# A change to a kernel

A Trainium2 kernel in raw Bass. Each change is traced through the code before it is run; then its result is given, and at the end why.

## The inputs

From the reference program:

~~~python
D_MODEL = 1024
BATCH = 1
SEQ = 256
DEPTH = 1
DEC_BATCH = 1
DEC_SEQ = 1024
PAST_LEN = 128
ATTN_HEADS = 8
ATTN_KV_HEADS = 2
HEAD_DIM = 64
ATTN_Q_WIDTH = ATTN_HEADS * HEAD_DIM
ATTN_KV_WIDTH = ATTN_KV_HEADS * HEAD_DIM
WINDOW = 128
ATTN_BLOCK = 128
NUM_BUCKETS = 32
MAX_DISTANCE = 128
GMLP_WIDTH = 512
GMLP_GROUPS = 4
GMLP_CHUNK = 128
SSD_INNER = 1024
SSD_HEAD_DIM = 64
SSD_HEADS = SSD_INNER // SSD_HEAD_DIM
SSD_GROUPS = 2
SSD_STATE = 128
SSD_CONV = 3
SSD_CHUNK = 128
SSD_XBC = SSD_INNER + 2 * SSD_GROUPS * SSD_STATE
N_DIR = 2
N_BRANCH = 3
FF_DIM = 4 * D_MODEL
EPS = 1e-6
NEG_INF = -1e30
IN_WIDTHS = (ATTN_Q_WIDTH, ATTN_KV_WIDTH, ATTN_KV_WIDTH, GMLP_WIDTH, GMLP_WIDTH,
             SSD_INNER, SSD_XBC, N_DIR * SSD_HEADS, N_BRANCH * D_MODEL)
IN_PROJ = sum(IN_WIDTHS)
kernel_name = 'hybrid_bidir_encoder'
~~~

The reference program's inputs, by name, type and shape:

~~~text
x_prompt: float32 [1, 256, 1024]
x_sample: float32 [1, 1024, 1024]
rel_bias: float32 [32, 8]
norm_mix_g: float32 [1, 1024]
w_in: float32 [1, 1024, 7456]
q_norm_g: float32 [1, 64]
k_norm_g: float32 [1, 64]
attn_sink: float32 [1, 8]
gmlp_ln_g: float32 [1, 512]
gmlp_ln_b: float32 [1, 512]
w_spatial: float32 [1, 4, 128, 128]
b_spatial: float32 [1, 4, 128]
conv_w: float32 [1, 3, 1536]
conv_b: float32 [1, 1536]
dt_bias: float32 [1, 2, 16]
a_log: float32 [1, 2, 16]
d_skip: float32 [1, 16]
ssd_norm_g: float32 [1, 1024]
w_up_attn: float32 [1, 512, 1024]
w_up_gmlp: float32 [1, 512, 1024]
w_up_ssd: float32 [1, 1024, 1024]
w_out: float32 [1, 1024, 1024]
norm_ff_g: float32 [1, 1024]
w_ff1: float32 [1, 1024, 4096]
w_ff2: float32 [1, 4096, 1024]
~~~

## The kernel

This version passes the check below. Parts that the changes do not touch are left out, as marked.

~~~python
from contextlib import ExitStack, contextmanager
import numpy as np
import concourse.bass as bass
from concourse import mybir
ALU = mybir.AluOpType
ACT = mybir.ActivationFunctionType
AX = mybir.AxisListType
F32 = mybir.dt.float32
F32R = mybir.dt.float32r
P = 128
D = 1024
SEQ_P, SEQ_S = 256, 1024
T = SEQ_P + SEQ_S
# ... lines 14 to 20 left out
FF = 4 * D
TPAD = T + 2 * P
_, C_K, _, _, _, C_Z, C_XBC, C_DT, C_GATE = np.cumsum(
    [0, 512, 128, 128, 512, 512, 1024, 1536, 32]).tolist()
IN_PROJ = C_GATE + 3 * D
N_QKV, N_UV, N_XBC, N_Z, N_GATE = 6, 8, 12, 8, 24
# ... lines 27 to 39 left out
GROUPS = ((0, 512), (512, 512), (1024, 256))
NG = len(GROUPS)
# ... lines 42 to 73 left out
def stage_semaphores(nc):
    used = []
    def sem(name):
        used.append(nc.alloc_semaphore(name=name))
        return used[-1]
# ... lines 79 to 85 left out
        ws = WeightStream(ctx, nc, lasting, a["w_tiles"])
# ... lines 87 to 103 left out
def three_products(pe, out, w_hi, w_lo, x_hi, x_lo, first, last):
    pe.matmul(out, w_hi, x_hi, start=first, stop=False)
    pe.matmul(out, w_lo, x_hi, start=False, stop=False)
    return pe.matmul(out, w_hi, x_lo, start=False, stop=last)
class WeightStream:
# ... lines 109 to 111 left out
        self.raw, self.hi, self.lo = sb("raw"), sb("hi", F32R), sb("lo", F32R)
# ... lines 113 to 115 left out
    def load(self, sp, s, n):
        if not (isinstance(n, int) and n < 2):
            sp.wait_ge(self.split_done, n - 1)
        src = self.tiles[n] if isinstance(n, int) else self.tiles[bass.ds(n, 1)].rearrange("o p c -> p (o c)")
        sp.dma_start(self.raw[:, s].rearrange("p k f -> p (k f)"), src).then_inc(self.raw_in[s], 16)
    def high_half(self, act, s, n):
        act.wait_ge(self.raw_in[s], n * 8 + (16 - 8 * s))
        act.activation(self.hi[:, s], self.raw[:, s], ACT.Identity).then_inc(self.hi_done, 1)
    def low_half(self, dve, s, n):
        dve.wait_ge(self.hi_done, n + 1)
        dve.tensor_tensor(self.lo[:, s], self.raw[:, s], self.hi[:, s].bitcast(F32),
                          ALU.subtract).then_inc(self.split_done, 1)
class Root:
# ... lines 129 to 134 left out
    def squares(self, act, g, ks=range(KD)):
        t0, n = GROUPS[g]
        for k in ks:
# ... lines 138 to 141 left out
            act.activation(to, self.x[:, k, t0:t0 + n], ACT.Square).then_inc(self.squared, 1)
    def add(self, dve, g, ks=range(1, KD)):
        t0, n = GROUPS[g]
# ... lines 145 to 152 left out
        t0, n = GROUPS[g]
# ... lines 154 to 165 left out
def project(nc, a, scratch, consts, ws, xn, bias, root, late, sem):
    xn_hi, xn_lo = xn
    masks, norm_g = consts["masks"], consts["norm_g"]
    with ExitStack() as ctx:
        def sb(name, shape, dt=F32):
# ... lines 171 to 185 left out
        rows, grown = squares[0:32], (x_T[0:32, 7], x_T[0:32, 6])
# ... lines 187 to 190 left out
        acc = ctx.enter_context(nc.psum_tensor("acc", [P, 3, 512], F32))
        aux = ctx.enter_context(nc.psum_tensor("aux", [P, 1536], F32))
# ... lines 193 to 210 left out
        curved = sem("uv_curved")
# ... lines 212 to 236 left out
        with nc.Block() as block:
            @block.sync
            def _(sp):
                sp.dma_start(norm_g[:], a["norm_g"]).then_inc(gain_in, 16)
                ws.load(sp, 0, 0)
                for i, (g, lo, hi) in enumerate(PIECES):
                    t0, n = GROUPS[g]
                    sp.dma_start(x_T[:, lo:hi, t0:t0 + n], a["x_T"][:, lo:hi, t0:t0 + n]).then_inc(x_in[i], 16)
# ... lines 245 to 268 left out
                def store_rows(d):
                    sp.wait_ge(rows_read, d + 1)
                    sp.dma_start(scratch["ac"][:, d].rearrange("c h t -> h c t"),
                                 rows[16 * d:16 * d + 16, d].rearrange("h (c t) -> h c t", c=NT)).then_inc(rows_stored, 16)
# ... lines 273 to 275 left out
                for f in range(F_UV, F_XBC):
                    if f > F_UV:
                        ws.load(sp, f % 2, f + 4)
                    sp.wait_ge(curved, f - F_UV + 1)
# ... lines 280 to 305 left out
                for at, (lo, hi) in enumerate(((0, END[1][1]), END[2])):
                    sp.wait_ge(xbc_ready, N_XBC + 1 + at)
                    sp.dma_start(xbc_T[N_XBC - 1, :, lo:hi], x_T[:, 1, lo:hi]).then_inc(stored[1], 16)
# ... lines 309 to 405 left out
            def _(act):
# ... lines 407 to 421 left out
                def round_qk(f):
# ... lines 423 to 425 left out
                    act.activation(qk_hi[:], x_T[:, qk_slot[f % 3]], ACT.Identity).then_inc(qk_high, 1)
                def square(f):
                    act.wait_ge(evacuated, 3 * f + 3)
                    if f >= 2:
                        act.wait_ge(qk_ready, f - 1)
                    act.activation(squares[:, f % 2], x_T[:, qk_slot[f % 3]], ACT.Square).then_inc(squared, 1)
# ... lines 432 to 442 left out
                for g, (t0, n) in enumerate(GROUPS):
                    act.wait_ge(dt_full, g + 1)
                    act.activation(dt_T[:, t0:t0 + n], aux[:, t0:t0 + n], ACT.Identity).then_inc(dt_copied, 1)
# ... lines 446 to 456 left out
                def copy_rows(d):
# ... lines 458 to 464 left out
                    act.activation(rows[:, d], aux[0:32, 0:T], ACT.Identity).then_inc(rows_read, 1)
                for f in range(F_UV, F_XBC):
# ... lines 467 to 469 left out
                    act.activation(x_T[:, f % 2], x_T[:, f % 2], ACT.Gelu_apprx_tanh).then_inc(curved, 1)
# ... lines 471 to 477 left out
                    if f == 12:
                        act.wait_ge(sums_full, 1)
                        for d in range(2):
# ... lines 481 to 483 left out
                            act.activation(scan[:, :, S_SUM, 16 * d:16 * d + 16],
                                           sums_of[:, d, 1].rearrange("p (c h) -> p c h", c=NT), ACT.Identity).then_inc(sums_exp, 1)
# ... lines 486 to 497 left out
                for i, (lo, hi) in enumerate(END):
                    act.wait_ge(end_done, i + 1)
                    act.activation(x_T[:, 1, lo:hi], x_T[:, 1, lo:hi], ACT.Silu).then_inc(xbc_ready, 1)
            @block.vector
            def _(dve):
                def lower_x(g, ks=range(KD)):
                    t0, n = GROUPS[g]
                    for k in ks:
                        dve.wait_ge(x_high, g * KD + k + 1)
                        dve.scalar_tensor_tensor(xn_lo[:, k, t0:t0 + n], x_T[:, k, t0:t0 + n], norm_g[:, 0, k:k + 1],
                                                 xn_hi[:, k, t0:t0 + n].bitcast(F32), ALU.mult, ALU.subtract).then_inc(x_low, 1)
                def evacuate(out, tile, g):
                    t0, n = GROUPS[g]
                    src = aux[:, t0:t0 + n] if isinstance(tile, int) and tile == 1 else acc[:, g, 0:n]
                    dve.wait_ge(acc_full, tile * 3 + (g + 1))
                    dve.tensor_tensor(out[:, t0:t0 + n], src, root[:, t0:t0 + n], ALU.mult).then_inc(evacuated, 1)
                def normalise(f):
# ... lines 515 to 521 left out
                    dve.tensor_tensor(qk_lo[:], slot, qk_hi[:].bitcast(F32), ALU.subtract).then_inc(qk_low, 1)
# ... lines 523 to 561 left out
                def dt_end():
# ... lines 563 to 566 left out
                    dve.scalar_tensor_tensor(dt_e[:], dt_u[:], -1.0, dt_e[:], ALU.add, ALU.subtract).then_inc(dt_chain, 1)
# ... lines 568 to 572 left out
                    dve.tensor_tensor(scan[:, :, S_DT], dt_in[:], dt_e[:], ALU.subtract).then_inc(dt_chain, 1)
# ... lines 574 to 586 left out
                for f in range(2, F_XBC):
# ... lines 588 to 599 left out
                    for g in range(NG):
# ... lines 601 to 622 left out
                def conv(s, j, split):
                    raw, out = conv_raw[:, s], x_T[:, s]
                    dve.wait_ge(conv_done, j * 2 + 2)
                    for g in range(NG):
                        evacuate(raw, j + F_XBC, g)
# ... lines 628 to 634 left out
                    dve.tensor_scalar(out, raw, taps[:, s, 1:2], taps[:, s, 3:4], ALU.mult, ALU.add).then_inc(conv_step, 1)
                    dve.wait_ge(conv_step, j * 3 + 1)
                    for lo, hi in parts:
                        dve.scalar_tensor_tensor(out[:, lo + 1:hi], raw[:, lo:hi - 1], taps[:, s, 0:1], out[:, lo + 1:hi],
                                                 ALU.mult, ALU.add).then_inc(conv_step, 1)
                    dve.wait_ge(conv_step, j * 3 + 3)
                    for lo, hi in parts:
                        dve.scalar_tensor_tensor(out[:, lo:hi - 1], raw[:, lo + 1:hi], taps[:, s, 2:3], out[:, lo:hi - 1],
                                                 ALU.mult, ALU.add).then_inc(conv_done, 1)
                def last_conv():
                    s, j = 1, N_XBC - 1
                    raw, out = conv_raw[:, s], x_T[:, s]
# ... lines 647 to 650 left out
                    for i, (a0, b0) in enumerate(END):
                        evacuate(raw, j + F_XBC, i)
                        dve.wait_ge(evacuated, j * 3 + (3 * F_XBC + i + 1))
                        dve.tensor_scalar(out[:, a0:b0], raw[:, a0:b0], taps[:, s, 1:2], taps[:, s, 3:4], ALU.mult, ALU.add).then_inc(end_step, 1)
                        dve.wait_ge(end_step, 2 * i + 1)
                        pieces = [(max(a0, lo), min(b0, hi), lo, hi) for lo, hi in parts if max(a0, lo) < min(b0, hi)]
                        for a1, b1, lo, hi in pieces:
                            first = max(a1, lo + 1)
                            left = dve.scalar_tensor_tensor(out[:, first:b1], raw[:, first - 1:b1 - 1], taps[:, s, 0:1], out[:, first:b1],
# ... lines 660 to 662 left out
                        for a1, b1, lo, hi in pieces:
                            last = min(b1, hi - 1)
                            right = dve.scalar_tensor_tensor(out[:, a1:last], raw[:, a1 + 1:last + 1], taps[:, s, 2:3], out[:, a1:last],
# ... lines 666 to 675 left out
class LateTiles:
    def __init__(self, ctx, nc, sem, ws, scratch, xn):
        self.ws, self.xn, self.first = ws, xn, 0
        self.acc = ctx.enter_context(nc.psum_tensor("late_acc", [P, 2, 512], F32))
        self.out = scratch["late_T"]
        self.stored = [sem(f"late_stored{s}") for s in range(2)]
        self.full, self.read, self.curved = (sem(f"late_{w}") for w in ("full", "read", "curved"))
    def load(self, sp, s, m):
        self.ws.load(sp, s, m + (B_LATE + self.first))
    def store(self, sp, s, m, curved=False):
        if curved:
            sp.wait_ge(self.curved, m + 1)
        else:
            sp.wait_ge(self.read, m * 3 + 3)
        at = m + self.first
        dst = self.out[at] if isinstance(at, int) else self.out[bass.ds(at, 1)].rearrange("o p t -> p (o t)")
        sp.dma_start(dst, self.result[:, s]).then_inc(self.stored[s], 16)
# ... lines 693 to 701 left out
    def product(self, pe, s, m, g, ks=range(KD)):
        t0, n = GROUPS[g]
# ... lines 704 to 708 left out
        for k in ks:
            mm = three_products(pe, self.acc[:, (s + g) % 2, 0:n], self.ws.hi[:, s, k], self.ws.lo[:, s, k],
# ... lines 711 to 713 left out
    def read_out(self, act, s, m, g):
        t0, n = GROUPS[g]
# ... lines 716 to 718 left out
        act.activation(self.result[:, s, t0:t0 + n], self.acc[:, (s + g) % 2, 0:n], ACT.Identity).then_inc(self.read, 1)
    def read_out_with(self, dve, s, m, g, root):
        t0, n = GROUPS[g]
# ... lines 722 to 726 left out
    def silu(self, act, s, m):
        act.wait_ge(self.read, m * 3 + 3)
        act.activation(self.result[:, s], self.result[:, s], ACT.Silu).then_inc(self.curved, 1)
class RelativeBias:
# ... lines 731 to 758 left out
    def store_rows(self, sp):
        sp.wait_ge(self.filled, 1)
        for lo in (0, P + T):
            for kind in range(2):
                sp.dma_start(self.scratch["k_halves"][kind, :, lo:lo + P], self.zeros[:]).then_inc(self.pads_out, 16)
            sp.dma_start(self.scratch["v_tok"][lo:lo + P, :], self.zeros[:]).then_inc(self.pads_out, 16)
# ... lines 765 to 778 left out
def attention_and_gmlp(nc, a, scratch, consts, bias, x_root, late, sem):
# ... lines 780 to 782 left out
    with ExitStack() as ctx:
        def sb(name, shape, dt=F32):
# ... lines 785 to 815 left out
        (small_in, shifted, shift_ok, turned, summed, mean, sq, var, ginv, root, vn, mixed, scaled, gated) = (
            sem("g_" + n) for n in ("small_in", "shifted", "shift_ok", "turned", "summed", "mean", "sq", "var", "inv",
                                    "root", "vn", "mixed", "scaled", "gated"))
# ... lines 819 to 821 left out
        with nc.Block() as block:
            @block.sync
            def _(sp):
# ... lines 825 to 835 left out
                for dst, src in ((w_sT[:], a["w_spatial_T"]), (ln_g[:], a["ln_g"]),
                                 (b_s[:].rearrange("p g t -> p (g t)"), a["b_spatial"].rearrange("o g t -> o (g t)").to_broadcast([P, E])),
                                 (ln_b[:], a["gmlp_ln_b"].to_broadcast([P, E]))):
                    sp.dma_start(dst, src).then_inc(small_in, 16)
# ... lines 840 to 842 left out
                for m in range(2):
                    late.load(sp, m, m + 2)
                    late.store(sp, m, m, True)
                def step(s, chunk, loads, gated_tile):
# ... lines 847 to 850 left out
                    late.store(sp, s, chunk + 2, gated_tile)
# ... lines 852 to 864 left out
            def _(pool):
                def load_qk(s, chunk):
# ... lines 867 to 872 left out
                    for i, to in enumerate((k_hi[0:HD], k_hi[HD:P], k_lo[0:HD], k_lo[HD:P])):
# ... lines 874 to 882 left out
            def _(pe):
                def scores(s, chunk, loads, between=lambda h: None):
                    pe.wait_ge(qk_in[s], loads)
                    for i, h in enumerate(ORDER):
# ... lines 887 to 934 left out
                def mix(s, chunk):
                    pe.wait_ge(vn, chunk + 1)
                    for g in range(G):
                        mm = pe.matmul(ps_g[:, g * P:(g + 1) * P], vt[:, s, g * P:(g + 1) * P], w_sT[:, g],
                                       start=True, stop=True)
                    mm.then_inc(mixed, 1)
                def step(s, chunk, loads, ahead):
# ... lines 942 to 947 left out
                    values(s, chunk, loads, lambda h: late.product(pe, s, chunk + 2, 2, [h]), lambda: mix(s, chunk))
# ... lines 949 to 965 left out
            def _(dve):
                def add_bias(s, chunk):
                    if not first(chunk, 2):
                        dve.wait_ge(t_full, chunk * 8 - 8)
                    for i, h in enumerate(ORDER):
# ... lines 971 to 1008 left out
                def gm_gate(s, chunk, stores):
                    dve.wait_ge(mixed, chunk + 1)
# ... lines 1011 to 1017 left out
                def step(s, chunk, stores, more=True, curved=True):
                    def read_out(g):
                        if curved:
# ... lines 1021 to 1048 left out
                for g in range(1, NG):
# ... lines 1050 to 1058 left out
            def _(act):
# ... lines 1060 to 1065 left out
                def results(s, chunk, stores, middle):
                    for h in range(HEADS):
# ... lines 1068 to 1070 left out
                        act.activation(PT[:, h % 4].rearrange("p b q -> p (b q)"), ps_t[:, h % 2, 0:W],
                                       ACT.Identity).then_inc(t_read, 1)
# ... lines 1073 to 1075 left out
                    act.activation(out[:, s].rearrange("p j q -> p (j q)"), ps_o[:], ACT.Identity).then_inc(o_read, 1)
                def gm_sum(s, chunk):
                    act.wait_ge(turned, chunk + 1)
                    act.activation(vt[:, s], ps_g[:], ACT.Identity, accum_out=gm_stat[:, s, 0:1]).then_inc(summed, 1)
                def gm_square(s, chunk):
                    act.wait_ge(mean, chunk + 1)
                    act.activation(waste[:], vt[:, s], ACT.Square, bias=gm_stat[:, s, 1:2],
# ... lines 1083 to 1086 left out
                def step(s, chunk, stores, more=True, curved=True):
                    def read_out(g):
                        if not curved:
# ... lines 1090 to 1099 left out
                    if curved:
# ... lines 1101 to 1113 left out
def state_space(nc, a, scratch, consts, late, ab, sem):
# ... lines 1115 to 1118 left out
    with ExitStack() as ctx:
# ... lines 1120 to 1172 left out
        with nc.Block() as block:
            @block.sync
            def _(sp):
# ... lines 1176 to 1179 left out
                def load_xbc(s, c, d):
                    rows = slice(8, N_XBC) if d else slice(0, N_XBC)
                    sp.dma_start(xbc[:, s, rows], scratch["xbc_T"][rows, :, bass.ds(c * P, P)].rearrange("j p t -> p j t")).then_inc(xbc_in[s], 16)
# ... lines 1183 to 1207 left out
                def store(s, n, c, d):
                    sp.wait_ge(y_out, n + 1)
                    sp.sem_inc(passed, 1)
                    if d:
                        sp.dma_start(scratch["y_T"][8:16, :, bass.ds(c * P, P)].rearrange("j p t -> p j t"),
                                     y[:, s].rearrange("p (j t) -> p j t", j=8)).then_inc(y_stored[s], 16)
                    else:
                        sp.dma_start(scratch["y_tok"][bass.ds(c, 1)].rearrange("o p d -> p (o d)"), y[:, s]).then_inc(y_stored[s], 16)
                def step(s, n, c, d, c2, d2):
# ... lines 1217 to 1242 left out
                    late.store(sp, s, n + BEFORE)
                    store(s, n, c, d)
# ... lines 1245 to 1273 left out
            def _(pe):
                def step(s, n, came, d):
# ... lines 1276 to 1303 left out
                    for j in range(8):
                        cols = slice(j * P, (j + 1) * P)
                        mm = pe.matmul(bank_a[:, cols], state[:, cols], cT[:, j // 4], start=True, stop=True)
# ... lines 1307 to 1309 left out
                    if not is_last(n):
# ... lines 1311 to 1314 left out
                        for g in range(SG):
                            cols = slice(g * 512, (g + 1) * 512)
                            mm = pe.matmul(bank_b[:, cols], b_tok[:, s, g * SN:(g + 1) * SN], x_end[:, cols], start=True, stop=True)
# ... lines 1318 to 1353 left out
            def _(act):
# ... lines 1355 to 1362 left out
                def square(s, n):
                    act.wait_ge(y_done, n + 1)
                    if not (isinstance(n, int) and n == NT):
                        act.wait_ge(sq_full, n - NT)
                    act.activation(sq[:].rearrange("p g k t -> p (g k t)"), y[:, s], ACT.Square).then_inc(squared, 1)
# ... lines 1368 to 1374 left out
                def step(s, n, d, came2, sums2, d2):
                    if not d:
# ... lines 1377 to 1381 left out
                        act.activation(x_tok[:, s], bank_a[:], ACT.Identity).then_inc(x_ready, 1)
# ... lines 1383 to 1385 left out
                    if normal:
                        square(1 - s, n - 1)
# ... lines 1388 to 1391 left out
                    if is_last(n):
# ... lines 1393 to 1396 left out
                        square(s, n)
# ... lines 1398 to 1420 left out
            def _(dve):
                dve.memset(state[:], 0.0).then_inc(state_ready, 1)
                def finish_y(s, n, d, came):
# ... lines 1424 to 1433 left out
                    else:
                        for j in range(8):
                            cols = slice(j * P, (j + 1) * P)
                            direct = dve.scalar_tensor_tensor(y[:, s, cols], xbc[:, s, j], d_col[:, j:j + 1], y[:, s, cols],
# ... lines 1438 to 1516 left out
def merge(nc, a, scratch, consts, ws, xn, ab, late_acc, sem):
    with ExitStack() as ctx:
        def sb(name, shape, dt=F32):
            return ctx.enter_context(nc.sbuf_tensor(name, shape, dt))
        m = Room()
        m.r_hi, m.r_lo = xn
        m.h = sb("h_T", [P, KD, T])
        m.sums = sb("sums", [P, T])
        m.gates = sb("gates", [P, 3, 2, 512])
# ... lines 1526 to 1528 left out
        m.u, m.mixed = sb("u_pairs", [P, 2, 2, T]), sb("u_mixed", [P, 5, T // 2])
        m.t_hi, m.t_lo = sb("t_hi", [P, 2, T // 2], F32R), sb("t_lo", [P, 2, T // 2], F32R)
        m.acc = ctx.enter_context(nc.psum_tensor("acc6", [P, 6, 512], F32))
# ... lines 1532 to 1558 left out
class Split:
    def __init__(self, sem, name, rows, src=None, gain=None):
        self.r_hi, self.r_lo, self.src, self.gain = *rows, src, gain
# ... lines 1562 to 1564 left out
    def round(self, act, g, k, src):
        t0, n = GROUPS[g]
        scale = 1.0 if self.gain is None else self.gain[:, k:k + 1]
        act.activation(self.r_hi[:, k, t0:t0 + n], src, ACT.Identity, scale=scale).then_inc(self.high, 1)
    def remainder(self, dve, g, k, src):
        t0, n = GROUPS[g]
        dve.wait_ge(self.high, g * KD + k + 1)
        low, high = self.r_lo[:, k, t0:t0 + n], self.r_hi[:, k, t0:t0 + n].bitcast(F32)
        if self.gain is None:
            dve.tensor_tensor(low, src, high, ALU.subtract).then_inc(self.low, 1)
        else:
            dve.scalar_tensor_tensor(low, src, self.gain[:, k:k + 1], high, ALU.mult, ALU.subtract).then_inc(self.low, 1)
    def scalar(self, act, g, came=lambda k: None):
        t0, n = GROUPS[g]
        for k in range(KD):
            came(k)
            self.round(act, g, k, self.src[:, k, t0:t0 + n])
    def vector(self, dve, g):
        t0, n = GROUPS[g]
        for k in range(KD):
            self.remainder(dve, g, k, self.src[:, k, t0:t0 + n])
UP_TURNS = 2 * KD * NG
UP_UNITS = 3 * KD * NG
class UpProducts:
    def __init__(self, sem, a, scratch, ws, m, xn, ab):
        self.a, self.scratch, self.ws, self.m = a, scratch, ws, m
# ... lines 1591 to 1595 left out
        ab.src = m.merged
    def turn(self, q):
        f, g = q // NG, q % NG
        return (f, g, 2 * q, 2) if f < KD else (f, g, UP_TURNS // 2 + q, 1)
    def load_gates(self, sp, q):
        f, g, unit, parts = self.turn(q)
        t0, n = GROUPS[g]
# ... lines 1603 to 1605 left out
        sp.dma_start(self.m.gates[:, q % 3, 0:parts, 0:n],
                     self.scratch["late_T"][(1 + branch) * KD + f % KD:(branch + parts) * KD + f % KD + 1:KD, :, t0:t0 + n]
                     .rearrange("b p t -> p b t")).then_inc(self.gate_in[q % 3], 16)
    def sync(self, sp):
        m, y_T = self.m, self.scratch["y_T"]
        for g in (1, 2):
            t0, n = GROUPS[g]
# ... lines 1613 to 1617 left out
        for f in range(2 * KD):
# ... lines 1619 to 1622 left out
            for g in range(NG):
                if NG * f + g + 3 < UP_TURNS:
                    self.load_gates(sp, NG * f + g + 3)
    def tensor(self, pe):
        m, ws = self.m, self.ws
        for q in range(UP_TURNS):
            f, g, unit, parts = self.turn(q)
            t0, n = GROUPS[g]
            if g == 0:
                pe.wait_ge(ws.split_done, B_UP_AB + f + 1)
            for part in range(parts):
# ... lines 1634 to 1637 left out
                for k in ks:
# ... lines 1639 to 1642 left out
                    mm = three_products(pe, m.acc[:, u % 6, 0:n], ws.hi[:, f % 2, k], ws.lo[:, f % 2, k],
                                        m.r_hi[:, k, t0:t0 + n], m.r_lo[:, k, t0:t0 + n], k == ks[0], k == ks[-1])
                mm.then_inc(m.full, 1)
    def scalar(self, act):
        m, ws = self.m, self.ws
        def gate(q):
            if q < UP_TURNS:
                f, g, unit, parts = self.turn(q)
                act.wait_ge(self.gate_scaled, q + 1)
                at = m.gates[:, q % 3, 0:parts, 0:GROUPS[g][1]]
# ... lines 1653 to 1668 left out
    def vector(self, dve):
        m, ws = self.m, self.ws
        def scale_gate(q):
            if q < UP_TURNS:
                f, g, unit, parts = self.turn(q)
                t0, n = GROUPS[g]
                dve.wait_ge(self.gate_in[q % 3], 16 * (q // 3 + 1))
                at = m.gates[:, q % 3, 0:parts, 0:n]
# ... lines 1677 to 1683 left out
        for q in range(UP_TURNS):
            f, g, unit, parts = self.turn(q)
            t0, n = GROUPS[g]
# ... lines 1687 to 1691 left out
            for part in range(parts):
                dve.wait_ge(m.full, unit + part + 1)
                gate = m.gates[:, q % 3, part, 0:n]
# ... lines 1695 to 1702 left out
class OutProduct:
    def __init__(self, sem, a, ws, m, up, consts):
        self.a, self.ws, self.m, self.up = a, ws, m, up
        self.sq = m.gates[:, 2]
        self.squared, self.added = sem("out_squared"), sem("out_added")
        self.x_in = [sem(f"out_x_in{k}") for k in range(KD)]
        rows = (m.r_hi, m.r_lo)
        self.split = Split(sem, "merged", rows, m.merged)
        self.next = Split(sem, "hn", rows, m.h, consts["norm_g"][:, 1])
    def sync(self, sp):
        self.up.c.wait_for(sp, NG - 1, KD - 1)
# ... lines 1714 to 1717 left out
    def tensor(self, pe):
        m, ws = self.m, self.ws
        for f in range(KD):
            pe.wait_ge(ws.split_done, B_OUT + f + 1)
            for g, (t0, n) in enumerate(GROUPS):
                u = UP_UNITS + NG * f + g
                pe.wait_ge(m.read, u - 5)
                for k in range(KD):
                    if f == 0:
                        self.split.wait_for(pe, g, k)
                    mm = three_products(pe, m.acc[:, u % 6, 0:n], ws.hi[:, f % 2, k], ws.lo[:, f % 2, k],
                                        m.r_hi[:, k, t0:t0 + n], m.r_lo[:, k, t0:t0 + n], k == 0, k == KD - 1)
                mm.then_inc(m.full, 1)
    def split_scalar(self, act, g):
        act.wait_ge(self.m.full, UP_UNITS - NG + g + 1)
        act.wait_ge(self.up.added, UP_TURNS - NG + g + 1)
        self.split.scalar(act, g)
    def scalar(self, act):
        m, ws = self.m, self.ws
        for g in range(NG):
            self.split_scalar(act, g)
        for f in range(KD):
            act.wait_ge(m.full, UP_UNITS + NG * f)
            ws.high_half(act, (f + 1) % 2, B_OUT + f + 1)
            for g, (t0, n) in enumerate(GROUPS):
                i = NG * f + g
# ... lines 1744 to 1747 left out
                act.activation(to, m.h[:, f, t0:t0 + n], ACT.Square).then_inc(self.squared, 1)
                if f == KD - 1:
                    self.next.scalar(act, g)
    def vector(self, dve):
        m, ws = self.m, self.ws
        def add_squares(i):
            t0, n = GROUPS[i % NG]
# ... lines 1755 to 1759 left out
        for f in range(KD):
            if f == 0:
                for g in range(NG):
# ... lines 1763 to 1765 left out
            for g, (t0, n) in enumerate(GROUPS):
                i = NG * f + g
# ... lines 1768 to 1770 left out
                dve.tensor_tensor(hh, hh, m.acc[:, u % 6, 0:n], ALU.add).then_inc(m.read, 1)
                if i > 3:
                    add_squares(i - 1)
                if f == KD - 1:
                    self.next.vector(dve, g)
        add_squares(NG * KD - 1)
class FeedForward:
    TILES, PAIRS, HALF, UNIT = FF // P, FF // P // 2, T // 2, T // 4
    PRODUCTS = (
        ((0, 3), ALU.add, 0, ((0, 0, ALU.add), (1, 1, ALU.add))),
        ((1, 3), ALU.subtract, 4, ((0, 0, ALU.add),)),
        ((3,), None, 2, ((0, 0, ALU.add), (1, 0, ALU.add))),
        ((2, 3), ALU.add, 5, ((1, 0, ALU.add), (1, 1, ALU.subtract))),
        ((0, 1), ALU.add, 6, ((0, 0, ALU.subtract), (0, 1, ALU.add))),
# ... lines 1785 to 1790 stand in the diff
        self.acc1, self.acc2 = m.acc[:, 3:6], m.acc[:, 0:3]
        self.banks = [m.acc[:, i, 0:self.UNIT] for i in (0, 1, 2)] + [late_acc[:, i, 0:self.UNIT] for i in range(2)] + [
            m.acc[:, i, 0:self.UNIT] for i in (3, 4, 5)]
        self.full1, self.relued, self.curved, self.mixed = (sem("ff_" + n) for n in ("full1", "relued", "curved", "mixed"))
        self.mixed_out, self.plain_out = sem("ff_mixed_out"), sem("ff_plain_out")
# ... lines 1796 to 1812 stand in the diff
            engine.wait_ge(self.stepped, n - i + 1)
        else:
            engine.wait_ge(self.full2, 8 * (i + 1))
    def sums_until(self, n):
        return sum(len(self.PRODUCTS[j // self.PAIRS][0]) == 2 for j in range(n + 1))
    def adds_until(self, i):
        return sum(4 * len(self.PRODUCTS[j][3]) for j in range(i + 1))
    def sync(self, sp):
        ws, m, H = self.ws, self.m, self.HALF
        def store(p):
            sp.wait_ge(self.mixed, p + 1)
            sp.dma_start(self.t_ops[0:5, p].rearrange("j p t -> p j t"), m.mixed[:]).then_inc(self.mixed_out, 16)
# ... lines 1825 to 1851 stand in the diff
                         m.h[:, 4 * mh:4 * mh + 4, H * th:H * (th + 1)]).then_inc(self.stored, 16)
        for t in range(2, self.TILES):
            ws.load(sp, t % 2, B_FF + t)
            if t % 2 == 0 and t >= 4:
# ... lines 1856 to 1873 stand in the diff
                store_quarter(0, 0, self.adds_until(3) + 4)
        store_quarter(0, 1, self.adds_until(4) + 4)
        for f in range(4):
            sp.wait_ge(self.added, self.adds_until(5) + 2 * f + 2)
            sp.dma_start(self.a["out_T"][4 + f, :, H:2 * H], m.h[:, 4 + f, H:2 * H]).then_inc(self.stored, 16)
        sp.wait_ge(self.stored, 16 * 7)
    def tensor(self, pe):
        m, ws, U = self.m, self.ws, self.UNIT
        pe.sem_inc(self.relued, 3)
        def sums_of_squares():
            pe.wait_ge(self.out.added, NG * (KD - 1))
            for g, (t0, n) in enumerate(GROUPS):
                mm = pe.matmul(self.acc2[:, g, 0:n], self.consts["masks"][:, ONES], m.sums[:, t0:t0 + n], start=True, stop=True)
            mm.then_inc(self.summed, 1)
        def first_layer(s, t, very_first=False):
            pe.wait_ge(ws.split_done, t + (B_FF + 1))
            for g, (t0, n) in enumerate(GROUPS):
                pe.wait_ge(self.relued, t * NG + (g + 1))
                if very_first:
                    pe.wait_ge(m.read, UP_UNITS + NG * (KD - 1) + g + 1)
                for k in range(KD):
                    if very_first:
                        self.out.next.wait_for(pe, g, k)
                    mm = three_products(pe, self.acc1[:, g, 0:n], ws.hi[:, s, k], ws.lo[:, s, k],
                                        m.r_hi[:, k, t0:t0 + n], m.r_lo[:, k, t0:t0 + n], k == 0, k == KD - 1)
                mm.then_inc(self.full1, 1)
                if very_first and g == 1:
                    sums_of_squares()
        first_layer(0, 0, True)
        first_layer(1, 1)
        with pe.Fori(1, self.PAIRS) as pair:
            for s in range(2):
                first_layer(s, pair * 2 + s)
        pe.wait_ge(self.logged, 3)
        for n in range(self.STEPS):
            i, k = n // self.PAIRS, n % self.PAIRS
            pe.wait_ge(self.w_low, n + 1)
            pe.wait_ge(self.t_low, n + 1)
            for b, bank in enumerate(self.banks):
                if k == 0 and i:
# ... lines 1914 to 1922 stand in the diff
                mm.then_inc(self.stepped, 1)
    def scalar(self, act):
        m, ws, U = self.m, self.ws, self.UNIT
        act.wait_ge(m.full, UP_UNITS + NG * KD)
        ws.high_half(act, 1, B_FF + 1)
        act.wait_ge(self.summed, 1)
        for g, (t0, n) in enumerate(GROUPS):
            act.activation(self.root[:, t0:t0 + n], self.acc2[:, g, 0:n], ACT.Ln, scale=1.0 / D, bias=self.consts["eps"][:, 0:1]).then_inc(self.logged, 1)
        act.wait_ge(self.logged, 3)
        for g, (t0, n) in enumerate(GROUPS):
            act.activation(self.root[:, t0:t0 + n], self.root[:, t0:t0 + n], ACT.Exp, scale=-0.5).then_inc(self.rooted, 1)
        self.out.split.wait_for(act, NG - 1, KD - 1)
        def curve(s, t, split=True, reused=True, pairs=None):
            if split:
                act.wait_ge(self.full1, t * NG)
                ws.high_half(act, (s + 1) % 2, t + (B_FF + 1))
            if s % 2 == 0 and reused:
                act.wait_ge(self.mixed, pairs)
                act.wait_ge(self.plain_out, pairs * 32)
            for g, (t0, n) in enumerate(GROUPS):
                act.wait_ge(self.relued, t * NG + (g + 4))
                act.activation(m.u[:, s // 2, s % 2, t0:t0 + n], self.relu_of(s, g)[:, 0:n], ACT.Square).then_inc(self.curved, 1)
        for t in range(4):
            curve(t, t, t > 0, False)
        with act.Fori(1, self.TILES // 4 - 1) as four:
            for s in range(4):
                curve(s, four * 4 + s, True, True, four * 2 + (s // 2 - 1))
        for t in range(self.TILES - 4, self.TILES):
            curve(t % 4, t, t < self.TILES - 1, True, t // 2 - 1)
        def copy(i):
            for b, bank in enumerate(self.banks):
# ... lines 1954 to 1976 stand in the diff
        m, ws, H, U = self.m, self.ws, self.HALF, self.UNIT
        ws.low_half(dve, 1, B_FF + 1)
        dve.wait_ge(self.rooted, 3)
        def mix(par, pairs_out, curved):
            dve.wait_ge(self.curved, curved)
            if pairs_out is not None:
                dve.wait_ge(self.mixed_out, pairs_out)
            even, odd = m.u[:, par, 0], m.u[:, par, 1]
            for j, (x, y, op) in enumerate(((even[:, 0:H], odd[:, H:T], ALU.add), (even[:, H:T], odd[:, H:T], ALU.subtract),
                                            (odd[:, 0:H], even[:, 0:H], ALU.subtract), (even[:, 0:H], even[:, H:T], ALU.add),
                                            (odd[:, 0:H], odd[:, H:T], ALU.add))):
                last = dve.tensor_tensor(m.mixed[:, j], x, y, op)
            last.then_inc(self.mixed, 1)
        def rectify(s, t, g, used=True):
            t0, n = GROUPS[g]
            dve.wait_ge(self.full1, t * NG + (g + 1))
            if used:
                dve.wait_ge(self.curved, t * NG + (g - 1))
            dve.scalar_tensor_tensor(self.relu_of(s, g)[:, 0:n], self.acc1[:, g, 0:n], 0.0, self.root[:, t0:t0 + n],
                                     ALU.max, ALU.mult).then_inc(self.relued, 1)
        def tile(s, t, split=True, mixes=True, pairs_out=None):
            if split:
                ws.low_half(dve, (s + 1) % 2, t + (B_FF + 1))
            for g in range(NG):
                rectify(s, t, g, not (isinstance(t, int) and t * NG + g < 2))
                if g == 0 and mixes and s % 2 == 0:
                    mix((s // 2 + 1) % 2, pairs_out, t * NG)
        for t in range(4):
            tile(t, t, t > 0, t > 0, None)
# ... lines 2006 to 2020 stand in the diff
                    dve.tensor_tensor(x, x, y, op).then_inc(self.w_sum, 1)
        def result(i, j, f, of, cols):
# ... lines 2023 to 2042 stand in the diff
            result(last, 0, b // 2, bank, slice(U * (b % 2), U * (b % 2 + 1)))
_SCRATCH = {
    "q_halves": (HEADS, 2, HD, T), "k_halves": (2, P, TPAD), "v_tok": (TPAD, P), "uv_T": (N_UV, P, T), "xbc_T": (N_XBC, P, T),
    "x_tok": (NT, P, SH * SHD), "b_tok": (NT, P, SG * SN), "late_T": (N_LATE, P, T), "scan": (NT, P, N_SCAN * 32), "ac": (NT, 2, 16, P), "grown": (NT, 2, 16, P), "bias_row": (HEADS, 512), "bias_rows": (P, HEADS * 512), "root": (P, T), "y_T": (16, P, T), "y_tok": (NT, P, SH * SHD),
    "t_ops": (7, FF // P // 2, P, T // 2),
}
def lay_out(inputs):
    i = {k: np.asarray(v) for k, v in inputs.items()}
    def tiles(w, cols):
        k, n = w.shape[0] // P, len(cols) // P
        return w[:, cols].reshape(k, P, n, P).transpose(2, 1, 0, 3).reshape(n, P, k * P)
    def by_partition(v):
        return v.reshape(-1, P).T
    w_in = i["w_in"][0]
    heads = [h for j in range(HEADS // 2) for h in (j, j + HEADS // 2)]
    q_cols = np.concatenate([np.arange(HD) + HD * h for h in heads])
    cols = np.concatenate([q_cols, np.arange(C_K, C_Z), np.arange(C_XBC, C_DT), np.arange(C_Z, C_XBC),
# ... lines 2060 to 2062 left out
    w_ff2 = i["w_ff2"][0].reshape(FF // P // 2, 2, P, 2, 512).transpose(0, 2, 3, 1, 4).reshape(FF // P // 2, P, 4, 512)
    out = {
        "x_T": x.T.reshape(KD, P, T).transpose(1, 0, 2),
        "w_tiles": np.concatenate([
            tiles(w_in, cols), tiles(np.concatenate([i["w_up_attn"][0][q_cols], i["w_up_gmlp"][0]], 0), all_cols),
            tiles(i["w_up_ssd"][0], all_cols),
            tiles(i["w_out"][0], all_cols), tiles(i["w_ff1"][0], np.arange(FF))], 0),
        "w_ff2": w_ff2,
        "w_dt": w_in[:, C_DT:C_DT + 32].reshape(KD, P, 32).transpose(1, 0, 2),
# ... lines 2072 to 2098 left out
~~~

## The check

Each version is built for the chip and then run in the instruction-level simulator with its race detector on. The run must end, and the outputs must be finite and agree with the reference within bounds. A version can fail by a data race, a semaphore race, a deadlock, NaN or inf, wrong values, a read of memory that it has not written, or a refusal by the build. The simulator fills memory that was never written with NaN and refuses most reads of bytes that still belong to an earlier tile.

## Change 1, to the kernel above

~~~diff
--- before.py
+++ after.py
@@ -1785,6 +1785,7 @@
         ((0,), None, 1, ((0, 1, ALU.add), (1, 1, ALU.add))),
         ((0, 2), ALU.subtract, 3, ((1, 1, ALU.add),)))
     STEPS = len(PRODUCTS) * PAIRS
+    RING = 6
     def __init__(self, sem, a, scratch, ws, m, out, consts, late_acc):
         self.a, self.ws, self.m, self.out, self.consts, self.t_ops = a, ws, m, out, consts, scratch["t_ops"]
         self.relu, self.root = m.gates[:, 0], m.sums
@@ -1796,17 +1797,27 @@
         self.summed, self.logged, self.rooted = (sem("hn_" + n) for n in ("summed", "logged", "rooted"))
         gates = m.gates[:].rearrange("p a b n -> p (a b n)")
         mixed = m.mixed[:].rearrange("p j t -> p (j t)")
-        self.t_raw = [gates[:, 1024 + self.HALF * i:1024 + self.HALF * (i + 1)] for i in range(3)]
-        self.t_hi, self.t_lo = ([near[:, i] for i in range(2)] + [far[:, 0, self.HALF * i:self.HALF * (i + 1)] for i in range(2)]
-                                for near, far in ((m.t_hi, m.r_hi), (m.t_lo, m.r_lo)))
-        self.w_raw = [ws.raw[:, i].rearrange("p k f -> p (k f)") for i in range(2)] + [mixed[:, 1024 * i:1024 * (i + 1)] for i in range(2)]
-        self.w_hi, self.w_lo = ([t[:, i // 2, 4 * (i % 2):4 * (i % 2) + 4] for i in range(4)] for t in (ws.hi, ws.lo))
-        self.staged = m.u[:, 0].rearrange("p e t -> p (e t)").rearrange("p (f t) -> p f t", f=4)
-        self.t_in, self.w_in = [sem(f"ff_t_in{i}") for i in range(3)], [sem(f"ff_w_in{i}") for i in range(4)]
+        early = m.u[:, 0].rearrange("p e t -> p (e t)")
+        H = self.HALF
+        def far(rows, i):
+            return rows[:, i // 2, H * (i % 2):H * (i % 2 + 1)]
+        self.t_raw = [gates[:, 1024 + H * i:1024 + H * (i + 1)] for i in range(3)] + [far(m.r_lo, 8 + i) for i in range(3)]
+        self.t_hi, self.t_lo = ([near[:, i] for i in range(2)] + [far(rows, i) for i in range(4)]
+                                for near, rows in ((m.t_hi, m.r_hi), (m.t_lo, m.r_lo)))
+        self.w_raw = [ws.raw[:, i].rearrange("p k f -> p (k f)") for i in range(2)] + [
+            t[:, 1024 * i:1024 * (i + 1)] for t in (early, mixed) for i in range(2)]
+        self.w_hi, self.w_lo = ([t[:, i // 2, 4 * (i % 2):4 * (i % 2) + 4].rearrange("p f c -> p (f c)") for i in range(4)]
+                                + [far(rows, 4 + i)[:, 0:512] for i in range(2)]
+                                for t, rows in ((ws.hi, m.r_hi), (ws.lo, m.r_lo)))
+        self.staged = m.u[:, 1].rearrange("p e t -> p (e t)").rearrange("p (f t) -> p f t", f=4)
+        self.t_in, self.w_in = ([sem(f"ff_{n}_in{i}") for i in range(self.RING)] for n in "tw")
         self.t_high, self.t_low, self.w_sum, self.w_high, self.w_low = (sem("ff_" + n) for n in (
             "t_high", "t_low", "w_sum", "w_high", "w_low"))
         self.stepped, self.full2, self.copied, self.added, self.stored = (sem("ff_" + n) for n in (
             "stepped", "full2", "copied", "added", "stored"))
+    def inner(self, n):
+        raw = self.t_raw[n % self.RING]
+        return raw.bitcast(F32) if n % self.RING > 2 else raw
     def step_done(self, engine, n):
         i, k = n // self.PAIRS, n % self.PAIRS
         if k < self.PAIRS - 1:
@@ -1825,27 +1836,33 @@
             for e in range(2):
                 sp.dma_start(self.t_ops[5 + e, p], m.u[:, p % 2, e, H * e:H * (e + 1)]).then_inc(self.plain_out, 16)
         def load_t(n):
-            i, p = n // self.PAIRS, n % self.PAIRS
+            i, p, s = n // self.PAIRS, n % self.PAIRS, n % self.RING
             if n < 3:
                 sp.wait_ge(self.mixed_out, 16 * (p + 1))
+            elif n < self.RING:
+                sp.wait_ge(self.full1, NG * self.TILES)
             else:
-                sp.wait_ge(self.t_low, n - 2)
-            sp.dma_start(self.t_raw[n % 3], self.t_ops[self.PRODUCTS[i][2], p]).then_inc(self.t_in[n % 3], 16)
+                sp.wait_ge(self.t_low, n - self.RING + 1)
+            src = self.t_ops[self.PRODUCTS[i][2], p]
+            sp.dma_start(self.t_raw[s], src.bitcast(F32R) if s > 2 else src).then_inc(self.t_in[s], 16)
         def load_w(n):
-            i, p = n // self.PAIRS, n % self.PAIRS
+            i, p, s = n // self.PAIRS, n % self.PAIRS, n % self.RING
             quarters = self.PRODUCTS[i][0]
             if n < 2:
                 sp.wait_ge(ws.split_done, B_FF + self.TILES - 1 + n)
             elif n < 4:
+                sp.wait_ge(self.mixed, self.PAIRS - 1)
+                sp.wait_ge(self.plain_out, 32 * (self.PAIRS - 1))
+            elif n < self.RING:
                 sp.wait_ge(self.mixed_out, 16 * self.PAIRS)
             else:
-                sp.wait_ge(self.w_low, n - 3)
+                sp.wait_ge(self.w_low, n - self.RING + 1)
             if len(quarters) == 2:
                 lo, hi = quarters
                 src = self.a["w_ff2"][p, :, lo:hi + 1:hi - lo]
-                sp.dma_start(self.w_raw[n % 4].rearrange("p (q f) -> p q f", q=2), src).then_inc(self.w_in[n % 4], 16)
+                sp.dma_start(self.w_raw[s].rearrange("p (q f) -> p q f", q=2), src).then_inc(self.w_in[s], 16)
             else:
-                sp.dma_start(self.w_raw[n % 4][:, 0:512], self.a["w_ff2"][p, :, quarters[0]]).then_inc(self.w_in[n % 4], 16)
+                sp.dma_start(self.w_raw[s][:, 0:512], self.a["w_ff2"][p, :, quarters[0]]).then_inc(self.w_in[s], 16)
         def store_quarter(mh, th, adds):
             sp.wait_ge(self.added, adds)
             sp.dma_start(self.a["out_T"][4 * mh:4 * mh + 4, :, H * th:H * (th + 1)].rearrange("f p t -> p f t"),
@@ -1856,18 +1873,18 @@
                 store(t // 2 - 2)
         load_w(0)
         load_t(0)
+        store(self.PAIRS - 2)
         load_w(1)
         load_t(1)
         load_t(2)
-        for p in (self.PAIRS - 2, self.PAIRS - 1):
-            store(p)
         load_w(2)
         load_w(3)
+        load_t(3)
+        store(self.PAIRS - 1)
         sp.wait_ge(self.plain_out, 32 * self.PAIRS)
-        for n in range(3, self.STEPS):
+        for n in range(4, self.STEPS):
             load_t(n)
-            if n > 3:
-                load_w(n)
+            load_w(n)
             if n == 5 * self.PAIRS:
                 store_quarter(1, 0, self.adds_until(3))
             if n == 6 * self.PAIRS:
@@ -1914,9 +1931,9 @@
                     pe.wait_ge(self.copied, 8 * (i - 1) + b + 1)
                 elif k == 0 and b >= 5:
                     pe.wait_ge(self.relued, NG * self.TILES + b - 4)
-                f, cols = b // 2, slice(U * (b % 2), U * (b % 2 + 1))
-                mm = three_products(pe, bank, self.w_hi[n % 4][:, f], self.w_lo[n % 4][:, f],
-                                    self.t_hi[n % 4][:, cols], self.t_lo[n % 4][:, cols], k == 0, k == self.PAIRS - 1)
+                rows, cols, s = slice(P * (b // 2), P * (b // 2 + 1)), slice(U * (b % 2), U * (b % 2 + 1)), n % self.RING
+                mm = three_products(pe, bank, self.w_hi[s][:, rows], self.w_lo[s][:, rows],
+                                    self.t_hi[s][:, cols], self.t_lo[s][:, cols], k == 0, k == self.PAIRS - 1)
                 if k == self.PAIRS - 1:
                     mm.then_inc(self.full2, 1)
             if k < self.PAIRS - 1:
@@ -1954,23 +1971,25 @@
                 act.wait_ge(self.full2, 8 * i + b + 1)
                 if b == 0 and i:
                     act.wait_ge(self.added, self.adds_until(i - 1))
+                elif b == 0:
+                    act.wait_ge(self.mixed, self.PAIRS)
+                    act.wait_ge(self.plain_out, 32 * self.PAIRS)
                 act.activation(self.staged[:, b // 2, U * (b % 2):U * (b % 2 + 1)], bank, ACT.Identity).then_inc(self.copied, 1)
-        act.wait_ge(self.plain_out, 32 * self.PAIRS)
         for n in range(self.STEPS):
-            i, k = n // self.PAIRS, n % self.PAIRS
-            if n >= 4:
-                if k == 3:
+            i, k, s = n // self.PAIRS, n % self.PAIRS, n % self.RING
+            if n >= self.RING:
+                if k == self.RING - 1:
                     copy(i - 1)
-                self.step_done(act, n - 4)
+                self.step_done(act, n - self.RING)
             else:
-                act.wait_ge(self.full1, NG * (self.TILES - 1 + n // 2))
-            act.wait_ge(self.t_in[n % 3], 16 * (n // 3 + 1))
-            act.activation(self.t_hi[n % 4], self.t_raw[n % 3], ACT.Identity).then_inc(self.t_high, 1)
+                act.wait_ge(self.full1, NG * (self.TILES - (n < 2)))
+            act.wait_ge(self.t_in[s], 16 * (n // self.RING + 1))
+            act.activation(self.t_hi[s], self.inner(n), ACT.Identity).then_inc(self.t_high, 1)
             if len(self.PRODUCTS[i][0]) == 2:
                 act.wait_ge(self.w_sum, self.sums_until(n))
             else:
-                act.wait_ge(self.w_in[n % 4], 16 * (n // 4 + 1))
-            act.activation(self.w_hi[n % 4].rearrange("p f c -> p (f c)"), self.w_raw[n % 4][:, 0:512], ACT.Identity).then_inc(self.w_high, 1)
+                act.wait_ge(self.w_in[s], 16 * (n // self.RING + 1))
+            act.activation(self.w_hi[s], self.w_raw[s][:, 0:512], ACT.Identity).then_inc(self.w_high, 1)
     def relu_of(self, s, g):
         return self.relu[:, (s * NG + g) % 2]
     def vector(self, dve):
@@ -2006,15 +2025,12 @@
         with dve.Fori(1, self.TILES // 4 - 1) as four:
             for s in range(4):
                 tile(s, four * 4 + s, True, True, four * 32 + (8 * s - 16))
-        for t in range(self.TILES - 4, self.TILES):
-            tile(t % 4, t, t < self.TILES - 1, True, 16 * (t // 2 - 1))
-        mix(1, 16 * (self.PAIRS - 1), NG * self.TILES)
         def add_quarters(n):
             i, k = n // self.PAIRS, n % self.PAIRS
             quarters, op = self.PRODUCTS[i][0:2]
             if len(quarters) == 2:
-                dve.wait_ge(self.w_in[n % 4], 16 * (n // 4 + 1))
-                x, y = self.w_raw[n % 4][:, 0:512], self.w_raw[n % 4][:, 512:1024]
+                dve.wait_ge(self.w_in[n % self.RING], 16 * (n // self.RING + 1))
+                x, y = self.w_raw[n % self.RING][:, 0:512], self.w_raw[n % self.RING][:, 512:1024]
                 if quarters == (0, 2):
                     dve.tensor_tensor(x, y, x, op).then_inc(self.w_sum, 1)
                 else:
@@ -2023,20 +2039,34 @@
             mh, th, op = self.PRODUCTS[i][3][j]
             hh = m.h[:, 4 * mh + f, H * th + cols.start:H * th + cols.stop]
             dve.tensor_tensor(hh, hh, of, op).then_inc(self.added, 1)
+        def remainders(n):
+            s = n % self.RING
+            dve.wait_ge(self.w_high, n + 1)
+            dve.tensor_tensor(self.w_lo[s], self.w_raw[s][:, 0:512], self.w_hi[s].bitcast(F32), ALU.subtract).then_inc(self.w_low, 1)
+            dve.wait_ge(self.t_high, n + 1)
+            dve.tensor_tensor(self.t_lo[s], self.inner(n), self.t_hi[s].bitcast(F32), ALU.subtract).then_inc(self.t_low, 1)
+        for t in range(self.TILES - 4, self.TILES - 1):
+            tile(t % 4, t, True, True, 16 * (t // 2 - 1))
+        t = self.TILES - 1
+        rectify(3, t, 0)
         add_quarters(0)
-        for n in range(self.STEPS):
+        add_quarters(1)
+        remainders(0)
+        remainders(1)
+        for g in range(1, NG):
+            rectify(3, t, g)
+        add_quarters(2)
+        for n in range(2, self.STEPS):
             i, k = n // self.PAIRS, n % self.PAIRS
             if n + 1 < self.STEPS:
                 add_quarters(n + 1)
-            j, f = divmod(k - 4, 4)
+            j, f = divmod(k - self.RING, 4)
             if i and 0 <= j < len(self.PRODUCTS[i - 1][3]):
                 dve.wait_ge(self.copied, 8 * (i - 1) + 2 * f + 2)
                 result(i - 1, j, f, self.staged[:, f], slice(0, H))
-            dve.wait_ge(self.w_high, n + 1)
-            dve.tensor_tensor(self.w_lo[n % 4].rearrange("p f c -> p (f c)"), self.w_raw[n % 4][:, 0:512],
-                              self.w_hi[n % 4].rearrange("p f c -> p (f c)").bitcast(F32), ALU.subtract).then_inc(self.w_low, 1)
-            dve.wait_ge(self.t_high, n + 1)
-            dve.tensor_tensor(self.t_lo[n % 4], self.t_raw[n % 3], self.t_hi[n % 4].bitcast(F32), ALU.subtract).then_inc(self.t_low, 1)
+            remainders(n)
+            if n == 2:
+                mix(1, 16 * (self.PAIRS - 1), NG * self.TILES)
         last = len(self.PRODUCTS) - 1
         for b, bank in enumerate(self.banks):
             dve.wait_ge(self.full2, 8 * last + b + 1)
~~~

### Trace

1. The diff, in order.
 - `RING = 6` replaces 3 inner raw slots and 4 slots elsewhere.
 - Layout: `t_raw[3..5]` go to `r_lo`; `t_hi/t_lo[2..5]` to rows 0 and 1 of `r_hi/r_lo`; `w_raw[2,3]` to `m.u[:, 0]`; `w_raw[4,5]` to `m.mixed`; `w_hi/w_lo[4,5]` to row 2; `staged` to `m.u[:, 1]`; six `t_in` and six `w_in`. `inner(n)` bitcasts slots 3 to 5.
 - SP: new waits in `load_t` and `load_w`, new order around `store(14)` and `store(15)`.
 - PE: slots modulo 6, row slices of flattened weights.
 - ACT: `copy` gains waits on `mixed` and `plain_out`; rounding is modulo 6.
 - DVE: the end of the first layer is reordered. `remainders(0)` and `remainders(1)` stand between group 0 and groups 1, 2 of tile 31; the last `mix` follows step 2.

2. Sizes. T=1280, H=640, U=320, PAIRS=16, TILES=32, NG=3, STEPS=112. `early` holds 2560 elements, of which 0:2048 are used. `mixed` holds 3200, 2048 used. `gates` holds 3072 and the inner raws end at 1024+1920=2944. `far(m.r_lo, 10)` is row 5, columns 0:640. `t_lo[2..5]` are rows 0 and 1, `w_lo[4,5]` is row 2, `t_raw[3..5]` are rows 4, 4 and 5, so nothing overlaps. `staged` is 4*640=2560, all of `m.u[:, 1]`. These fit.

3. Are the `r_hi` and `r_lo` rows free when overwritten? `load_t(3)` waits `full1 >= 96`. PE increments `full1` once per group with the group's last matmul, and the Trainium skill's TensorE page states that matmuls complete in program order. At 96 all of tile 31's reads are over. ACT at n=2..5 waits `NG * (TILES - 0)` = 96, and DVE writes the low halves after `w_high` and `t_high`. At n=0,1 ACT waits 93, and weight slots 0 and 1 are both in `ws.hi[:, 0]`, last read by tile 30. Closed.

4. Is `m.u[:, 0]` free for `load_w(2)`? Pair 14 (tiles 28, 29) is its last tenant. `load_w(2)` waits `mixed >= 15` and `plain_out >= 480`. `mixed` reaches 15 in `tile(2, 30)`. `store(14)` precedes `load_w(2)` on SP and `store(15)` follows, so 480 can only mean pairs 0 to 14. Closed by the program order of the stores.

5. `m.mixed` for `load_w(4)`: it waits `mixed_out >= 256`, all 16 stores, with `store(15)` issued earlier on SP. No race. `load_t(3)` reads `t_ops[0, 3]`; `store(14)` waited `mixed >= 15`, and that mix waited `mixed_out >= 224`, so the data had landed.

6. Does SP reach everything the first steps need? `load_w(0)` waits `split_done >= B_FF+31`; `load_t(0)` waits `mixed_out >= 16`; `store(14)` waits `mixed >= 15`; `load_w(1)` waits `split_done >= B_FF+32`, supplied by `low_half` in `tile(2, 30)`. `load_t(3)` needs `full1` 96. PE's tile 31, group 2, waits `relued >= 31*3+3 = 96`, which is the initial 3 plus 93 rectifies through tile 30. PE therefore reaches 96 without any tile-31 rectify, and SP is not the place that stalls.

7. DVE at the end of the first layer. After `tile(2, 30)`, `relued` is 3+93=96. `rectify(3, 31, 0)` waits `full1 >= 94` and `curved >= 92`. ACT's tile 30 curves need `relued` 94, 95, 96, so `curved` reaches 93. The rectify runs and `relued` becomes 97. `add_quarters(0)` and `add_quarters(1)` wait for `w_in[0]` and `w_in[1]` at 16, which arrive by step 6. Then `remainders(0)` runs `dve.wait_ge(self.w_high, 1)`.

8. Who raises `w_high`? Only ACT, in the step loop: `act.activation(self.w_hi[s], ...).then_inc(self.w_high, 1)`. What stands before that loop on ACT? The printed `for t in range(self.TILES - 4, self.TILES): curve(...)` is untouched by the diff, which alters only the body of `copy` and removes the `plain_out` wait after it. So `curve(3, 31, False, True, 14)` must finish first.

9. Run `curve` for t=31, s=3. There is no split, and `s % 2` is 1, so no pair wait. For each g: `act.wait_ge(self.relued, t * NG + (g + 4))`.
 - g=0: 93+4 = 97, met by the rectify in step 7.
 - g=1: 93+5 = 98. It needs `rectify(3, 31, 1)`.
 - g=2: 93+6 = 99. It needs `rectify(3, 31, 2)`.
 On DVE, `for g in range(1, NG): rectify(3, t, g)` stands after both `remainders` calls. ACT waits at `relued >= 98` with the value 97; DVE waits at `w_high >= 1` with the value 0.

10. Can another engine raise either semaphore? `relued` has one other increment, `pe.sem_inc(self.relued, 3)`, already in the 97; the baseline t=0, g=0 wait of 4 = 3+1 confirms the count. `w_high` is made in this class and is raised only on ACT. Could ACT start step 0 ahead of the curve? The wait sits on its own in-order stream, and the Trainium skill's PSUM page states that ScalarE and VectorE queues are strict FIFO. Nothing breaks the cycle.

11. The rest, briefly. PE waits at step 0 for `w_low >= 1`, which never comes. SP passes `load_t(3)` and then stops in `store(15)` for `mixed >= 16`, since that mix stands after step 2 on DVE. In `copy(0)`, `staged` overwrites pair 15's tiles only after `mixed >= 16` and `plain_out >= 512`, which is sound but never reached. `inner` gives F32 views for ACT and DVE reads, and the DMA bitcasts its source to match `r_lo`, so no operand is an evident refusal.

12. Weighing. The slot reuse checked in steps 3 to 5 is ordered, so no race is expected before the stall. The cycle of steps 7 to 10 holds on every schedule: ACT needs tile 31's second rectify before its first rounding, while DVE needs the first rounding before that rectify. The forecast is a deadlock at the end of the first layer.

Verdict before the run: it deadlocks (chance of passing: 3 in 100).

### Result

The version was refused by the build.

~~~text
ValueError: only gpsimd can initiate dmas that cast (dtypes that differ, or float32r to float32r), but attempted to cast in_=AP(tensor=DRamTensorHandle(name='s_t_ops', shape=VecI64([7, 16, 128, 640]), dtype=dt.float32r, base_partition=0, manual_sbuf_range=None, manual_base_name=None, donated_from=None), offset=245760, ap=[[640, 128], [1, 640]], const_val=None, runtime_checks=(), dep_tracking_offset=None) to out=AP(tensor=SBTensorHandle(name='xn_lo', shape=VecI64([128, 8, 1280]), dtype=dt.float32r, base_partition=0, manual_sbuf_range=None, manual_base_name=None, donated_from=None), offset=5120, ap=[[10240, 128], [1, 640]], const_val=None, runtime_checks=(), dep_tracking_offset=None)
  line 1537, in merge: @block.sync
  line 1541, in _: ff.sync(sp)
  line 1882, in sync: load_t(3)
  line 1847, in load_t: sp.dma_start(self.t_raw[s], src.bitcast(F32R) if s > 2 else src).then_inc(self.t_in[s], 16)
~~~

## Trying a fix

The message refuses `load_t(3)` because both sides are float32r. Offset 245760 is 3*128*640, so the source is `t_ops[0, 3]`. Offset 5120 is 4*1280, row 4 of `xn_lo`, the slot `far(m.r_lo, 8)`. The change's `src.bitcast(F32R) if s > 2 else src` set this off: a float32r source is read as float32, so a float32r destination casts, which SP may not do. Slots 4 and 5 repeat it. A repair needs float32 on both sides; `inner(n)` already gives that view, so the one DMA line covers all slots and `load_w` needs nothing. Behind the refusal stands the deadlock of trace steps 7 to 10, so `rectify(3, 31, 1)` and `rectify(3, 31, 2)` must also precede `remainders(0)`.

~~~diff
--- before.py
+++ after.py
@@ -1845,5 +1845,5 @@
                 sp.wait_ge(self.t_low, n - self.RING + 1)
             src = self.t_ops[self.PRODUCTS[i][2], p]
-            sp.dma_start(self.t_raw[s], src.bitcast(F32R) if s > 2 else src).then_inc(self.t_in[s], 16)
+            sp.dma_start(self.inner(n), src).then_inc(self.t_in[s], 16)
         def load_w(n):
             i, p, s = n // self.PAIRS, n % self.PAIRS, n % self.RING
@@ -2052,8 +2052,8 @@
         add_quarters(0)
         add_quarters(1)
+        for g in range(1, NG):
+            rectify(3, t, g)
         remainders(0)
         remainders(1)
-        for g in range(1, NG):
-            rectify(3, t, g)
         add_quarters(2)
         for n in range(2, self.STEPS):
~~~

The DMA now joins two float32 views and keeps the six slots. On DVE all three rectifies of tile 31 precede the first `w_high` wait: `relued` reaches 99, ACT leaves `curve`, and step 0 can round. Group 2 needs `curved` at 94, which ACT gives after `relued` 97. The last `mix` still follows step 2, whose four loads precede `store(15)`. The remaining risk is an ordering that the refusal hid, in the reused rows or in left-out lines; a pass is likely. Chance of passing: 85 in 100.

The patched version passed the check.

The pass confirms that the two edits together suffice for the check; the patched version was not run on a chip. The patch cures the refusal. The reorder, which no run tested alone, gives up the placing of `remainders(0)` and `remainders(1)` between tile 31's rectifies; interleaving roundings with curves on ACT could keep it. The forecast's "four loads" miscounts: DVE's step 2 depends on three, `load_t(2)`, `load_w(2)` and `load_w(3)`.

## Why change 1 failed

The Trainium skill's DMA page states the deciding rule: a cast during DMA needs a DMA issued from GpSimd, and a float32r destination always casts. Before the change all inner raw slots lay in `gates`, a float32 tensor. No run showed the second fault. Its rule is that two in-order engines stop when each waits for an increment behind the other's wait. The old order put every rectify before the first `w_high` wait.

On a chip. The build refuses this version, so no program exists and nothing reaches a chip.

The trace in hindsight. Step 11 went wrong: "the DMA bitcasts its source to match `r_lo`, so no operand is an evident refusal". It assumed that equal dtypes make a plain copy, and did not test that against the issuing engine. Step 2 placed these slots in `r_lo` but checked only their extents.

The cycle of steps 7 to 10 recounts correctly on the printed lines, but it was never run: the refusal comes first, and the patched version removes the cycle by its order on DVE. Its pass agrees with those steps without proving them. The ranking in step 12 missed that a refusal precedes any stall.

To carry over. When a change makes a buffer declared float32r the target of a DMA from SP or ACT, check the dtype of the destination view itself: bitcasting the source to float32r still counts as a cast, while a float32 view on both sides does not.
